# Short-convolution output projection rewritten as a plain blocked product over all eight channel chunks, with the hidden-quadrant tiles reused to hold split operands and weights

A Trainium2 kernel in Tile, reviewed for correctness before it was run.

## The reference

~~~python
import math
import jax, jax.numpy as jnp
from jax import lax
import numpy as np
D_MODEL = 1024
BATCH = 1
SEQ = 1024
DEPTH = 2
DEC_BATCH = 8
DEC_SEQ = 4
PAST_LEN = 8192
PAGE_SIZE = 128
N_MIXERS = 2
GLA_HEADS = 4
GLA_DK = D_MODEL // 2
GLA_DV = D_MODEL
GLA_DK_HEAD = GLA_DK // GLA_HEADS
GLA_DV_HEAD = GLA_DV // GLA_HEADS
GLA_GATE_RANK = 16
GLA_TAU = 16.0
GLA_CHUNK = 64
GLA_IN = 2 * GLA_DK + 2 * GLA_DV + GLA_GATE_RANK
CONV_WIDTH = 3
D_FF = 4 * D_MODEL
N_GLA = (DEPTH + 1) // 2
N_CONV = DEPTH // 2
ALPHA = (2 * DEPTH) ** 0.25
BETA = (8 * DEPTH) ** -0.25
LN_EPS = 1e-5
RMS_EPS = 1e-6
kernel_name = "gla_shortconv_hybrid_step"
def layer_norm(x, g, b):
    xf = x.astype(jnp.float32)
    mu = jnp.mean(xf, axis=-1, keepdims=True)
    var = jnp.mean(jnp.square(xf - mu), axis=-1, keepdims=True)
    return ((xf - mu) * lax.rsqrt(var + LN_EPS) * g.astype(jnp.float32) + b.astype(jnp.float32)).astype(x.dtype)
def gla_core(q, k, v, g, s0):
    bsz, t, nh, dk = q.shape
    dv = v.shape[-1]
    c = GLA_CHUNK if t % GLA_CHUNK == 0 else t
    n = t // c
    def blk(a):
        return a.reshape(bsz, n, c, nh, a.shape[-1]).transpose(0, 3, 1, 2, 4)
    q, k, v, g = blk(q), blk(k), blk(v), blk(g)
    b = jnp.cumsum(g, axis=3)
    b_last = b[..., -1:, :]
    q_dec = q * jnp.exp(b)
    k_dec = k * jnp.exp(-b)
    causal = jnp.tril(jnp.ones((c, c), dtype=bool))
    scores = jnp.where(causal, jnp.einsum('bhnid,bhnjd->bhnij', q_dec, k_dec), 0.0)
    o_intra = jnp.einsum('bhnij,bhnjv->bhniv', scores, v)
    kv = jnp.einsum('bhncd,bhncv->nbhdv', k * jnp.exp(b_last - b), v)
    decay = jnp.exp(b_last[..., 0, :]).transpose(2, 0, 1, 3)
    def step(s, inp):
        dec, kv_n = inp
        return dec[..., None] * s + kv_n, s
    s_final, s_prev = lax.scan(step, s0, (decay, kv))
    o_inter = jnp.einsum('bhncd,nbhdv->bhncv', q_dec, s_prev)
    o = (o_intra + o_inter).transpose(0, 2, 3, 1, 4).reshape(bsz, t, nh, dv)
    return o, s_final
def gla_mixer(x, s0, w_in, w_gate_up, b_gate, norm_g, w_o):
    bsz, t, _ = x.shape
    proj = x @ w_in
    q, k, v, r, gl = jnp.split(proj, [GLA_DK, 2 * GLA_DK, 2 * GLA_DK + GLA_DV, 2 * GLA_DK + 2 * GLA_DV], axis=-1)
    log_a = jax.nn.log_sigmoid((gl @ w_gate_up + b_gate).astype(jnp.float32)) / GLA_TAU
    q = q.astype(jnp.float32).reshape(bsz, t, GLA_HEADS, GLA_DK_HEAD) * (GLA_DK_HEAD ** -0.5)
    k = k.astype(jnp.float32).reshape(bsz, t, GLA_HEADS, GLA_DK_HEAD)
    v = v.astype(jnp.float32).reshape(bsz, t, GLA_HEADS, GLA_DV_HEAD)
    g = log_a.reshape(bsz, t, GLA_HEADS, GLA_DK_HEAD)
    o, s = gla_core(q, k, v, g, s0.astype(jnp.float32))
    o = o * lax.rsqrt(jnp.mean(jnp.square(o), axis=-1, keepdims=True) + RMS_EPS) * norm_g.astype(jnp.float32)
    o = o.reshape(bsz, t, GLA_DV).astype(x.dtype) * jax.nn.silu(r)
    return o @ w_o, s.astype(s0.dtype)
def conv_mixer(x, buf, w_in, w_conv, w_out):
    t = x.shape[1]
    bg, cg, h = jnp.split(x @ w_in, 3, axis=-1)
    u = cg * h
    full = jnp.concatenate([buf.astype(u.dtype), u], axis=1)
    conv = full[:, 0:t, :] * w_conv[0]
    for i in range(1, CONV_WIDTH):
        conv = conv + full[:, i:i + t, :] * w_conv[i]
    return (bg * conv) @ w_out, full[:, -(CONV_WIDTH - 1):, :].astype(buf.dtype)
def mlp(x, w_up, w_down):
    return jnp.square(jax.nn.relu(x @ w_up)) @ w_down
def trunk(x, gla_states, conv_bufs, gla_w_in, gla_w_gate_up, gla_b_gate, gla_norm_g, gla_w_o,
          conv_w_in, conv_w_conv, conv_w_out, mlp_w_up, mlp_w_down, ln1_g, ln1_b, ln2_g, ln2_b):
    new_gla, new_conv = [], []
    for i in range(DEPTH):
        j = i // N_MIXERS
        if i % N_MIXERS == 0:
            h, s = gla_mixer(x, gla_states[j], gla_w_in[j], gla_w_gate_up[j], gla_b_gate[j], gla_norm_g[j], gla_w_o[j])
            new_gla.append(s)
        else:
            h, s = conv_mixer(x, conv_bufs[j], conv_w_in[j], conv_w_conv[j], conv_w_out[j])
            new_conv.append(s)
        x = layer_norm(ALPHA * x + h, ln1_g[i], ln1_b[i])
        x = layer_norm(ALPHA * x + mlp(x, mlp_w_up[i], mlp_w_down[i]), ln2_g[i], ln2_b[i])
    return x, jnp.stack(new_gla), jnp.stack(new_conv)
def setup_inputs(seed: int = 0) -> dict:
    key = jax.random.key(seed)
    ks = jax.random.split(key, 20)
    nrm = jax.random.normal
    f32 = jnp.float32
    return {
        "x_prompt": nrm(ks[0], (BATCH, SEQ, D_MODEL), f32),
        "x_sample": nrm(ks[1], (DEC_BATCH, DEC_SEQ, D_MODEL), f32),
        "state_gla": 0.5 * nrm(ks[2], (N_GLA, DEC_BATCH, GLA_HEADS, GLA_DK_HEAD, GLA_DV_HEAD), f32),
        "state_conv": nrm(ks[3], (N_CONV, DEC_BATCH, CONV_WIDTH - 1, D_MODEL), f32),
        "gla_w_in": nrm(ks[4], (N_GLA, D_MODEL, GLA_IN), f32) * D_MODEL ** -0.5,
        "gla_w_gate_up": nrm(ks[5], (N_GLA, GLA_GATE_RANK, GLA_DK), f32) * GLA_GATE_RANK ** -0.5,
        "gla_b_gate": 0.1 * nrm(ks[6], (N_GLA, GLA_DK), f32),
        "gla_norm_g": 1.0 + 0.01 * nrm(ks[7], (N_GLA, GLA_HEADS, GLA_DV_HEAD), f32),
        "gla_w_o": nrm(ks[8], (N_GLA, GLA_DV, D_MODEL), f32) * (GLA_DV ** -0.5 * BETA),
        "conv_w_in": nrm(ks[9], (N_CONV, D_MODEL, 3 * D_MODEL), f32) * D_MODEL ** -0.5,
        "conv_w_conv": nrm(ks[10], (N_CONV, CONV_WIDTH, D_MODEL), f32) * CONV_WIDTH ** -0.5,
        "conv_w_out": nrm(ks[11], (N_CONV, D_MODEL, D_MODEL), f32) * (D_MODEL ** -0.5 * BETA),
        "mlp_w_up": nrm(ks[12], (DEPTH, D_MODEL, D_FF), f32) * D_MODEL ** -0.5,
        "mlp_w_down": nrm(ks[13], (DEPTH, D_FF, D_MODEL), f32) * (D_FF ** -0.5 * BETA),
        "ln1_g": 1.0 + 0.01 * nrm(ks[14], (DEPTH, D_MODEL), f32),
        "ln1_b": 0.01 * nrm(ks[15], (DEPTH, D_MODEL), f32),
        "ln2_g": 1.0 + 0.01 * nrm(ks[16], (DEPTH, D_MODEL), f32),
        "ln2_b": 0.01 * nrm(ks[17], (DEPTH, D_MODEL), f32),
    }
def reference(x_prompt, x_sample, state_gla, state_conv, gla_w_in, gla_w_gate_up, gla_b_gate, gla_norm_g,
              gla_w_o, conv_w_in, conv_w_conv, conv_w_out, mlp_w_up, mlp_w_down, ln1_g, ln1_b, ln2_g, ln2_b):
    weights = (gla_w_in, gla_w_gate_up, gla_b_gate, gla_norm_g, gla_w_o, conv_w_in, conv_w_conv, conv_w_out,
               mlp_w_up, mlp_w_down, ln1_g, ln1_b, ln2_g, ln2_b)
    gla0 = jnp.zeros((N_GLA, BATCH, GLA_HEADS, GLA_DK_HEAD, GLA_DV_HEAD), state_gla.dtype)
    conv0 = jnp.zeros((N_CONV, BATCH, CONV_WIDTH - 1, D_MODEL), state_conv.dtype)
    y_prompt, gla_p, conv_p = trunk(x_prompt, gla0, conv0, *weights)
    y_sample, gla_s, conv_s = trunk(x_sample, state_gla, state_conv, *weights)
    return (y_prompt, y_sample, gla_p, gla_s, conv_p, conv_s)
_drawn_inputs = setup_inputs
def setup_inputs(seed=0):
    import zlib
    import numpy as np
    out = dict(_drawn_inputs(seed))
    spreads = {}
    factors = {'gla_norm_g': 25.161, 'ln1_g': 3.602, 'ln1_b': 3.472, 'ln2_g': 3.824, 'ln2_b': 10.027}
    for name, (base, spread) in spreads.items():
        noise = np.random.default_rng([zlib.crc32(name.encode()), seed]).standard_normal(out[name].shape)
        drawn = base * np.exp(spread * noise) if base else spread * noise
        out[name] = __import__('jax').numpy.asarray(drawn.astype(out[name].dtype))
    for name, factor in factors.items():
        out[name] = (out[name] * factor).astype(out[name].dtype)
    return out
~~~

## The kernel before

This version passed the check below.

Parts that the change does not touch are left out, as marked.

~~~python
import math
from contextlib import ExitStack
import concourse.bass as bass
import concourse.tile as tile
from concourse import mybir
from concourse.masks import make_identity
from concourse._compat import with_exitstack
F32 = mybir.dt.float32
F32R = mybir.dt.float32r
U8 = mybir.dt.uint8
AF = mybir.ActivationFunctionType
ALU = mybir.AluOpType
PSUM = bass.MemoryType.PSUM
P = 128
D = 1024
KC = D // P
SEQ = 1024
NSEQ = 8
LSEQ = 4
NS = NSEQ * LSEQ
NTOK = SEQ + NS
TGS = [(0, 384), (384, 384), (768, 288)]
TT = [(t * P, P) for t in range(8)] + [(SEQ, NS)]
H = 4
DK = 128
DV = 256
RANK = 16
CH = 64
TAU = 16.0
DFF = 4096
ALPHA = 4 ** 0.25
LN_EPS = 1e-5
RMS_EPS = 1e-6
RINGW = 392
NRING = 8
KB = 1
PE_GHZ = 2.24
WARM = 8
D_VAR, D_RSTD, D_FIN = 6000, 500, 1000
NW = 4
STEP = 800
NT = 264
TH = 2 * NT
NB = 8
AHEAD = 2
UP = (1, 2, 5, 6, 3, 7, 4)
DOWN = (7, 1, 6, 4, 2, 5, 3)
# ... lines 48 to 50 left out
def hybrid_step(ctx, tc, x_prompt, x_sample, state_gla, state_conv, gla_w_in, gla_w_gate_up, gla_b_gate,
# ... lines 52 to 55 left out
    V, A, G, PE = nc.vector, nc.scalar, nc.gpsimd, nc.tensor
    count = [0]
    const = ctx.enter_context(tc.tile_pool(name="const", bufs=1))
    zp = ctx.enter_context(tc.tile_pool(name="zp", bufs=1))
    glac = ctx.enter_context(ExitStack())
    gx = glac.enter_context(tc.tile_pool(name="gx", bufs=1))
    psp = glac.enter_context(tc.tile_pool(name="psp", bufs=8, space=PSUM))
    rawp = glac.enter_context(tc.tile_pool(name="rawp", bufs=3))
    wp = glac.enter_context(tc.tile_pool(name="wp", bufs=NW))
    ringp = glac.enter_context(tc.tile_pool(name="ringp", bufs=NRING))
    small = glac.enter_context(tc.tile_pool(name="small", bufs=2))
    def nm(s):
        count[0] += 1
        return f"{s}{count[0]}"
    def ps():
        return psp.tile([P, 512], F32, tag="ps", name=nm("ps"))
    def ring():
        return ringp.tile([P, RINGW], F32, tag="ring", name=nm("ring"))
    def raw():
        return rawp.tile([P, D], F32, tag="raw", name=nm("raw"))
    ones_r = const.tile([P, P], F32R, name="ones_r")
    ident = const.tile([P, P], F32, name="ident")
    cbuf = const.tile([P, 288], F32, name="cbuf")
    make_identity(nc, ident)
    epst = {}
    for e in (LN_EPS, RMS_EPS):
        epst[e] = const.tile([P, 1], F32, name=f"eps{len(epst)}")
        V.memset(epst[e], e)
    ones_d = gx.tile([P, P], F32, name="ones_d")
    V.memset(ones_d, 1.0 / D)
    V.tensor_copy(ones_r, ones_d)
    XH = [gx.tile([P, KC, n], F32R, name=f"XH{i}") for i, (_, n) in enumerate(TGS)]
    XL = [gx.tile([P, KC, n], F32R, name=f"XL{i}") for i, (_, n) in enumerate(TGS)]
    zflat = zp.tile([P, KC * NTOK], F32, name="Z")
    Z = zflat.rearrange("p (k n) -> p k n", n=NTOK)
    ACC = [Z[:, :, t0:t0 + n] for t0, n in TGS]
    gconst = glac.enter_context(tc.tile_pool(name="gconst", bufs=1))
# ... lines 93 to 97 left out
    mask_p = gconst.tile([P, P], U8, name="mask_p")
# ... lines 99 to 102 left out
    blk = gconst.tile([NS, NSEQ], F32, name="blk")
# ... lines 104 to 109 left out
    mask_s = gconst.tile([NS, NS], U8, name="mask_s")
    V.tensor_copy(mask_s, mask_sf)
    reset = gconst.tile([P, 384 + NS], mybir.dt.bfloat16, name="reset")
# ... lines 113 to 115 left out
    sT = [gconst.tile([P, P], F32, name=f"sT{i}") for i in range(2)]
    for s_ in sT:
        V.memset(s_, 0.0)
    sTs = gconst.tile([P, NS], F32, name="sTs")
# ... lines 120 to 125 left out
    seq = gconst.tile([P, 2], F32, name="seq")
# ... lines 127 to 129 left out
    rep4 = gconst.tile([P, NS], F32, name="rep4")
# ... lines 131 to 151 left out
    def issue():
# ... lines 153 to 160 left out
        hi = wp.tile([P, D], F32R, tag="whi", name=nm("whi"))
        lo = wp.tile([P, D], F32R, tag="wlo", name=nm("wlo"))
        if centered:
            mean = small.tile([P, 1], F32, tag="wmean", name=nm("wmean"))
# ... lines 165 to 191 left out
    def need(key):
        for chain in list(later):
            while chain[1] == key and chain[2]:
                run_one(chain)
    def mm(out, w, x, start=True, stop=True):
        PE.matmul(out, w, x, start=start, stop=stop)
        cost(out.shape[-1], 4)
    def mm3(out, wh, wl, xh, xl, first, last):
        PE.matmul(out, wh, xh, start=first, stop=False)
        PE.matmul(out, wh, xl, start=False, stop=False)
        PE.matmul(out, wl, xh, start=False, stop=last)
        cost(out.shape[-1], 3)
    def proj(unit, tg):
# ... lines 205 to 211 left out
        return acc
    def accumulate(us, hs, tg, first=False, last=None):
        n = TGS[tg][1]
        z = ACC[tg]
        while last is not None and tg in waiting:
            need(("centered", waiting[0]))
        sums = [None, None]
# ... lines 219 to 254 left out
    def mean_over(src, n):
        hi = ringp.tile([P, RINGW], F32R, tag="ring", name=nm("ring"))
        lo = ringp.tile([P, RINGW], F32R, tag="ring", name=nm("ring"))
        V.tensor_copy(hi[:, :n], src[:, :n])
        V.tensor_sub(lo[:, :n], src[:, :n], f32(hi[:, :n]))
        def product():
            out = ps()
            PE.matmul(out[:, :n], ones_r, hi[:, :n], start=True, stop=False)
# ... lines 263 to 266 left out
    def layer_norm(tg, sums, pg, pb):
# ... lines 268 to 270 left out
        if tg == 2:
            V.tensor_add(cbuf, sums[0][:, :n], sums[1][:, :n])
            return
        def split():
            V.tensor_add(sums[0][:, :n], sums[0][:, :n], sums[1][:, :n])
            box["mean"] = mean_over(sums[0], n)
        def var():
            box["var"] = box["mean"]()
        def rstd():
            box["rstd"] = rstd_of(box["var"], n, LN_EPS)
        def finish(k):
            pair = z[:, k:k + 2, :]
            V.tensor_tensor(pair, pair, box["rstd"][:, :n].unsqueeze(1).to_broadcast([P, 2, n]), op=ALU.mult)
# ... lines 284 to 292 left out
    def center_next():
# ... lines 294 to 297 left out
        def total():
            need(("x", tg))
            s = box["s"] = small.tile([P, 384], F32, tag="s", bufs=1, name=nm("s"))
            G.tensor_add(s[:, :n], z[:, 0, :], z[:, 1, :])
            for k in range(2, KC):
                G.tensor_add(s[:, :n], s[:, :n], z[:, k, :])
        def split():
            box["mean"] = mean_over(box["s"], n)
        def mean():
# ... lines 307 to 358 left out
    wg2 = ringp.tile([P, RINGW], F32R, tag="ring", name="wg2")[:, :KC * 2 * RANK].rearrange("p (k r) -> p k r", k=KC)
# ... lines 360 to 368 left out
    w_gate = gconst.tile([96, H * DK], F32R, name="w_gate")
# ... lines 370 to 381 left out
    par = const.tile([P, row], F32, name="par")
# ... lines 383 to 385 left out
    gl = [gconst.tile([96, n], F32R, name=f"gl{i}") for i, (_, n) in enumerate(TGS)]
    with tc.tile_pool(name="gp", bufs=3) as gp:
        def gt(tag, shape, bufs=3, dt=F32):
            return gp.tile(shape, dt, tag=tag, bufs=bufs, name=nm(tag))
# ... lines 390 to 463 left out
        def rms(h, tg, o):
            n = TGS[tg][1]
            box = {}
            def squares():
# ... lines 468 to 470 left out
                (V if tg == 2 else G).tensor_add(box["a"][:, :n], box["a"][:, :n], box["b"][:, :n])
            def split():
                box["mean"] = mean_over(box["a"], n)
            def var():
                box["var"] = box["mean"]()
            def norm():
                rstd = rstd_of(box["var"], n, RMS_EPS, D // DV)
                for m in range(2):
# ... lines 479 to 497 left out
        def core(h, qkk, uv, dec, o):
# ... lines 499 to 548 left out
            def chunks(t, k2t, st, vt):
# ... lines 550 to 556 left out
                S = state["S"]
# ... lines 558 to 570 left out
            def sample(k2t, st, vt):
# ... lines 572 to 601 left out
                def state(j):
                    for g in range(4):
                        S = s0[j][:, g, :]
# ... lines 605 to 637 left out
        for h in range(H):
# ... lines 639 to 641 left out
            for tg in range(3):
                qkk.append(queries_keys(h, tg, bs[tg], uq, uk, dec))
                if tg == 0 and held is not None:
                    held()
                if (h, tg) == (0, 1):
# ... lines 647 to 665 left out
            def out(tg, hs=hs, uo=uo, h=h, last=last):
                accumulate(uo, hs[tg], tg, first=h == 0, last=(col["ln1g"], col["ln1b"]) if last else None)
                if tg == 2:
                    issue()
                    issue()
            for tg in range(3):
                if last and tg == 2:
                    out(0)
                    out(1)
# ... lines 675 to 683 left out
                    bs.append(gate(h + 1, tg))
            if last:
                out(2)
            else:
                held = lambda out=out: out(2)
    explog()
    for tg in range(2):
        need(("x", tg))
    glac.close()
    def pool(name, **kw):
        return tc.tile_pool(name=name, bufs=1, reuse_waits="tile", **kw)
    work = ctx.enter_context(pool("work"))
    psq = ctx.enter_context(pool("psq", space=PSUM))
    hp = ctx.enter_context(pool("hp"))
    top = ctx.enter_context(ExitStack())
    htop = top.enter_context(pool("htop"))
    z2 = work.tile([P, KC * NTOK], F32, name="Z2")
    Z2 = z2.rearrange("p (k n) -> p k n", n=NTOK)
    SB = work.tile([P, NB, 512], F32, name="SB")
    cst = cbuf[:, 0:KC * 16].rearrange("p (j s) -> p j s", s=16)
    cnew = cbuf[:, KC * 16:KC * 34].rearrange("p (j s) -> p j s", s=18)
    HQ = {}
    def quads(p_, *qs):
        for q in qs:
            HQ[q] = [p_.tile([P, TH], F32, name=nm(f"H{q}_")) for s in range(NB)]
    quads(hp, 11, 22)
    quads(htop, 21, 12)
    def two(ap):
        return ap.rearrange("p (a b) -> p a b", b=NT)
    def ps2():
        return psq.tile([P, 1024], F32, tag="ps2", bufs=4, name=nm("pq"))
    def cols(ps_):
        return ps_.rearrange("p (a b) -> p a b", b=512)[:, :, 0:NT]
    def wt():
        return work.tile([P, 512], F32, tag="raw", bufs=6, name=nm("raw"))
    def tt():
        return work.tile([P, TH], F32, tag="tt", bufs=2, name=nm("tt"))
    def big():
        return work.tile([P, 4, TH], F32, tag="big", bufs=1, name=nm("big"))
    def split(src, n, tag, bufs, p_=work):
        p_ = p_[0] if isinstance(p_, list) else p_
        hi = p_.tile([P, n], F32R, tag=tag + "h", bufs=bufs, name=nm(tag + "h"))
        lo = p_.tile([P, n], F32R, tag=tag + "l", bufs=bufs, name=nm(tag + "l"))
        w = src.shape[-1]
        A.copy(hi[:, :w], src)
        V.tensor_sub(lo[:, :w], src, f32(hi[:, :w]))
        return hi, lo
    def load(queue, dst, src, **kw):
        if len(src.shape) == 3:
            dst = dst.rearrange("p (a b) -> p a b", b=src.shape[2])
        queue.dma_start(dst, src, **kw)
    def tq(t, i, j, k):
        return t[:, i * 4 + k, j * TH:(j + 1) * TH]
    def product(out, wh, wl, bh, bl, first, last, tiles=(0, 1), at=0):
        for i, (w, b) in enumerate(((wh, bh), (wh, bl), (wl, bh))):
            for n in tiles:
                c = at + n * 512
                PE.matmul(out[:, c:c + NT], w, b[:, n * NT:(n + 1) * NT], start=first and i == 0, stop=last and i == 2)
                cost(NT, 1)
    class Unit:
        def __init__(self, quad, plan, slot, *where):
            kind, self.blocks, self.leads = plan
            self.quad, self.slot, self.where = quad, slot, where or ("w", 3)
            self.sums = kind != "raw"
            self.fresh = kind != "on"
            self.behind = in_sb.get(slot) if self.sums else None
            self.reads = in_sb[slot] if "SB" in self.blocks else None
            if self.sums:
                in_sb[slot] = self
            self.issued, self.parts, self.dst = 0, None, None
        def ready(self):
            return self.behind is None or self.behind.parts is not None
        def issue(self):
            i, b = self.issued, self.blocks[self.issued]
            self.issued += 1
            if self.dst is None:
                self.dst = SB[:, self.slot, :] if self.sums else wt()
            if b == "SB":
                self.reads.issue_all()
            src = SB[:, self.slot, :] if b == "SB" else self.quad(b)
            if i == 0 and self.fresh:
                load(nc.sync, self.dst, src)
            else:
                load(nc.gpsimd, self.dst, src, accum_op=ALU.add)
        def issue_all(self):
            while self.issued < len(self.blocks):
                self.issue()
        def split(self):
            self.issue_all()
            dst = SB[:, self.slot, :] if self.dst is None else self.dst
            self.parts = split(dst, 512, *self.where)
            return self.parts
    def last_tokens():
        n, z = TGS[2][1], ACC[2]
        room = big()
        v, y, t = (room.rearrange("p a b -> p (a b)")[:, i * n:(i + 1) * n] for i in range(3))
        box = {}
        def split_():
            box["parts"] = split(cbuf, TH, "b", 5)
        def var():
            box["var"] = ps2()[:, 0:n]
            for i, part in enumerate(box["parts"]):
                PE.matmul(box["var"], ones_r, part[:, 0:n], start=i == 0, stop=i == 1)
            cost(n, 2)
        def rstd_():
            V.tensor_scalar(v, box["var"], LN_EPS, None, op0=ALU.add)
            A.activation(y, box["var"], AF.Ln, bias=epst[LN_EPS])
            A.activation(y, y, AF.Exp, scale=-0.5)
            V.tensor_mul(t, y, y)
            V.scalar_tensor_tensor(t, t, -0.5, v, op0=ALU.mult, op1=ALU.mult)
            V.scalar_tensor_tensor(y, t, 1.5, y, op0=ALU.add, op1=ALU.mult)
        def finish(k):
            pair = z[:, k:k + 2, :]
            V.tensor_tensor(pair, pair, y.unsqueeze(1).to_broadcast([P, 2, n]), op=ALU.mult)
            for i in (k, k + 1):
                A.activation(z[:, i, :], z[:, i, :], AF.Identity, scale=par[:, col["ln1g"] + i:col["ln1g"] + i + 1],
                             bias=par[:, col["ln1b"] + i:col["ln1b"] + i + 1])
        after(("x", 2), (3000, split_), (3000, var), (3000, rstd_),
              *[(3000, lambda k=k: finish(k)) for k in range(0, KC, 2)])
    in_sb = {}
    ONE, TWO, SUM, ON1, ON2 = (11000,), (15000, 9000), (21000, 14000), (12000,), (17000, 9000)
    WUP = {1: ("raw", (11,), ONE), 2: ("raw", (12,), ONE), 5: ("sum", (21, 22), SUM), 6: ("on", (11,), ON1),
           3: ("on", (12,), ON1), 7: ("sum", (11, 21), SUM), 4: ("raw", (22,), ONE)}
    WDOWN = {7: ("raw", (11, 21), TWO), 1: ("raw", (11,), ONE), 6: ("raw", (11, "SB"), TWO), 4: ("raw", (22,), ONE),
             2: ("raw", (12,), ONE), 5: ("on", (), ()), 3: ("on", (11, 12), ON2)}
    EARLY = ("sum", (21, 22), SUM)
    ALL = ("sum", (11, 12, 21, 22), (40000, 32000, 24000, 16000))
    steps = []
    def step(prep, work_, done, n=0, units=()):
        steps.append((prep, work_, done, n * 122, units))
    def hook(fn):
        step(None, None, fn)
    def up(x, pairs, relu):
        def blocks(prod, box):
            if prod == 1:
                return [split(tq(x, 0, 0, k), TH, "b", 5) for k in range(4)]
            if prod == 2:
                return [split(tq(x, 1, 0, k), TH, "b", 5) for k in range(4)]
            if prod == 3:
                return [split(tq(x, 1, 1, k), TH, "b", 5) for k in range(4)]
            out = []
            for k in range(4):
                if prod == 7:
                    t = tt()
                    V.tensor_sub(t, tq(x, 1, 1, k), tq(x, 0, 1, k))
                else:
                    if prod == 5:
                        if k == 0:
                            box["T"] = big()
                        t = box["T"][:, k, :]
                        V.tensor_sub(t, tq(x, 0, 0, k), tq(x, 0, 1, k))
                    else:
                        t = box["T"][:, k, :]
                        if prod == 6:
                            V.tensor_add(t, t, tq(x, 1, 1, k))
                        else:
                            V.tensor_sub(t, t, tq(x, 1, 0, k))
                out.append(split(t, TH, "b", 5))
            return out
        def done(prod, s, acc):
            h11, h12, h21, h22 = (two(HQ[q][s]) for q in (11, 12, 21, 22))
            p = cols(acc)
            def final(h, sign):
                if relu:
                    A.activation(h, h, AF.Relu, scale=sign)
                    A.activation(h, h, AF.Square)
            if prod == 1:
                A.copy(h11, p)
                A.copy(h21, p)
            elif prod == 2:
                V.tensor_add(h11, h11, p)
                final(h11, 1.0)
            elif prod == 5:
                A.copy(h12, p)
                A.copy(h22, p)
            elif prod == 6:
                V.tensor_sub(h21, h21, p)
                V.tensor_add(h12, h12, h21)
            elif prod == 3:
                V.tensor_add(h12, h12, p)
                final(h12, 1.0)
            elif prod == 7:
                V.tensor_add(h21, h21, p)
                V.tensor_add(h22, h22, h21)
# ... lines 868 to 873 left out
        for prod in UP:
            for i, (s, quad) in enumerate(pairs):
                b2 = {}
                u = Unit(quad, WUP[prod], s)
                def prep(prod=prod, i=i, u=u, b2=b2):
                    b2["w"] = u.split()
                    if i == 0:
                        if prod == 1:
                            need(("ln", 0))
                        if prod == 5:
                            need(("ln", 1))
                            need(("x", 2))
                        box["b"] = blocks(prod, box)
                    b2["b"] = box["b"]
                def work_(b2=b2):
                    acc = b2["acc"] = ps2()
                    wh, wl = b2["w"]
                    for k in range(4):
                        bh, bl = b2["b"][k]
                        product(acc, wh[:, k * P:(k + 1) * P], wl[:, k * P:(k + 1) * P], bh, bl, k == 0, k == 3)
                step(prep, work_, lambda prod=prod, s=s, b2=b2: done(prod, s, b2["acc"]), 24, (u,))
            if prod in hooks:
                hook(hooks.pop(prod))
    hooks = {}
    def down(z, pairs, last, final=False):
        def block(prod, s, part=slice(0, TH)):
            h11, h12, h21, h22 = (HQ[q][s] for q in (11, 12, 21, 22))
            src = {7: h12, 1: h11, 6: h11, 4: h12, 2: h21, 5: h11, 3: h22}[prod]
            if prod == 7:
                V.tensor_sub(h12, h22, h12)
            elif prod == 6:
                V.tensor_add(h11, h11, h12)
            elif prod == 4:
                V.tensor_sub(h12, h11, h21)
            out = split(src[:, part], TH, "b", 5)
            if prod == 2:
                V.tensor_sub(h11, h11, h22)
            return out
        def done(prod, m, acc):
            p = cols(acc)
            z11, z12, z21, z22 = (two(tq(z, i, j, m)) for i in range(2) for j in range(2))
            if prod in (1, 6):
                if prod == 1 and m == 0:
                    box["R"] = big()
                r = two(box["R"][:, m, :])
            if prod == 7:
                V.tensor_sub(z21, z21, p)
                V.tensor_sub(z22, z22, p)
            elif prod == 1:
                A.copy(r, p)
                V.tensor_add(z11, z11, p)
            elif prod == 6:
                V.tensor_sub(r, r, p)
                V.tensor_add(z12, z12, r)
                V.tensor_sub(z21, z21, r)
                V.tensor_sub(z22, z22, r)
            elif prod == 4:
                V.tensor_sub(z21, z21, p)
            elif prod == 2:
                V.tensor_add(z11, z11, p)
            elif prod == 5:
                V.tensor_add(z12, z12, p)
                V.tensor_sub(z22, z22, p)
            else:
                V.tensor_add(z12, z12, p)
        def done_part(prod, j, n, acc):
            p = cols(acc)
            z12, z22 = (z[:, i * 4 + 2 * j:i * 4 + 2 * j + 2, TH + n * NT:TH + (n + 1) * NT] for i in range(2))
            V.tensor_add(z12, z12, p)
            if prod == 5:
                V.tensor_sub(z22, z22, p)
        box = {}
        n = len(pairs)
        groups = [[i] for i in range(n - 2)] + [[n - 2, n - 1]]
        def down_units(prod, g, *where):
            if prod == 3 and n == 4:
                us = [Unit(pairs[i][1], ALL, i, *where) for i in g]
            else:
                us = [Unit(pairs[i][1], WDOWN[prod], pairs[i][0], *where) for i in g]
            return us, [Unit(pairs[i][1], EARLY, pairs[i][0]) for i in g if prod == 1]
        for prod in DOWN[:5] if last else DOWN:
            accs = {}
            for g in groups:
                b2 = {}
                us, more = down_units(prod, g)
                def prep(prod=prod, g=g, b2=b2, us=us):
                    for i, u in zip(g, us):
                        b2[i] = u.split(), block(prod, pairs[i][0])
                def work_(g=g, b2=b2, accs=accs):
                    for m in range(4):
                        if 0 in g:
                            accs[m] = ps2()
                        for i in g:
                            (wh, wl), (bh, bl) = b2[i]
                            c = slice(m * P, (m + 1) * P)
                            product(accs[m], wh[:, c], wl[:, c], bh, bl, i == 0, i == n - 1)
                def finish(prod=prod, g=g, accs=accs):
                    if n - 1 in g:
                        for m in range(4):
                            done(prod, m, accs[m])
                step(prep, work_, finish, 24 * len(g), us + more)
            if prod in hooks:
                hook(hooks.pop(prod))
        if not last:
            return
        wbox = []
        for prod in DOWN[5:]:
            ws = {}
            for t in range(2):
                accs = {}
                for g in groups:
                    b2 = {}
                    us = down_units(prod, g, "r", NB, wbox)[0] if t == 0 else []
                    def prep(prod=prod, t=t, g=g, b2=b2, ws=ws, us=us):
                        if not wbox:
                            top.close()
                            wbox.append(top.enter_context(pool("wres")))
                        for i, u in zip(g, us):
                            ws[i] = u.split()
                        for i in g:
                            b2[i] = block(prod, pairs[i][0], slice(t * NT, (t + 1) * NT))
                    def work_(t=t, g=g, b2=b2, ws=ws, accs=accs):
                        for m in range(4):
                            if 0 in g and m % 2 == 0:
                                accs[m // 2] = ps2()
                            for i in g:
                                (wh, wl), (bh, bl) = ws[i], b2[i]
                                c = slice(m * P, (m + 1) * P)
                                product(accs[m // 2], wh[:, c], wl[:, c], bh, bl, i == 0, i == n - 1, (0,), m % 2 * 512)
                    def finish(prod=prod, t=t, g=g, accs=accs):
                        if n - 1 in g:
                            for j in range(2):
                                done_part(prod, j, t, accs[j])
                    step(prep, work_, finish, 12 * len(g), us)
                if (prod, t) in hooks:
                    hook(hooks.pop((prod, t)))
        def again():
            top.close()
            quads(top.enter_context(pool("htop")), 21, 12)
        if not final:
            hook(again)
    def rstd(pt, tn, p_):
        stats = p_.tile([P, 2, V.BN_STATS_DIM], F32, tag="stats", bufs=2, name=nm("stats"))
        for i in range(2):
            V.bn_stats(stats[:tn, i, :], pt[:tn, i * 512:i * 512 + 512])
        mv = p_.tile([P, V.BN_AGGR_DIM], F32, tag="mv", bufs=2, name=nm("mv"))
        V.bn_aggr(mv[:tn, :], stats[:tn, :, :])
        rs = p_.tile([P, 4], F32, tag="rs", bufs=2, name=nm("rs"))
# ... lines 1022 to 1036 left out
    HT = [(t * P, min(P, TH - t * P)) for t in range(5)]
    ybox = {}
    def norm(z, th, tiles, pg, pb):
        def front(t, box):
            t0, tn = HT[t]
# ... lines 1042 to 1066 left out
        boxes = {t: {"due": True} for t in tiles}
        todo_ = [(300, lambda: front(tiles[0], boxes[tiles[0]]))]
        for a, b in zip(tiles, (*tiles[1:], None)):
            if b is not None:
                todo_.append((3200 if a == tiles[0] else 400, lambda b=b: front(b, boxes[b])))
            todo_.append((2800, lambda a=a: back(a, boxes[a])))
        after(("ln", th), *todo_)
    def norms(z, pg, pb):
        hooks[2] = lambda: norm(z, 0, (0, 1, 2, 3, 4), pg, pb)
        hooks[3, 0] = lambda: norm(z, 1, (0, 1), pg, pb)
        hooks[3, 1] = lambda: norm(z, 1, (2, 3, 4), pg, pb)
    def start_sum(z, x):
        for k in range(KC):
            A.mul(z[:, k, :], x[:, k, :], ALPHA)
    def mlp(layer, x, z):
        wu = mlp_w_up[layer].rearrange("(k p) c -> p k c", p=P)
        wd = mlp_w_down[layer]
        hooks[6] = lambda: start_sum(z, x)
        for b in range(2):
            pu, pd = [], []
            for s in range(NB):
                c = [(b * NB + s + 16 * i) * P for i in range(2)]
                def qu(ij, c=c):
                    i, j = ij // 10 - 1, ij % 10 - 1
                    return wu[:, j * 4:j * 4 + 4, c[i]:c[i] + P]
                def qd(ij, c=c):
                    i, j = ij // 10 - 1, ij % 10 - 1
                    return wd[c[j]:c[j] + P, i * 512:i * 512 + 512]
                pu.append((s, qu))
                pd.append((s, qd))
            up(x, pu, True)
            if b == 1:
                if layer == 0:
                    norms(z, col["ln2g"], col["ln2b"])
                else:
                    hooks[2] = ending
                    hooks[3, 0] = lambda: rows_later((4, 5), 4000)
            down(z, pd, b == 1, layer == 1)
    def conv(x, z):
        cw = conv_w_in[0].rearrange("(k p) c -> p k c", p=P)
        base = {"b": 0, "c": D, "h": 2 * D}
        hooks[2] = states_in
        hooks[6] = lambda: start_sum(z, x)
        def taps(row, j, cg, hh, bg, sign):
            w = [par[:, col["conv"] + i * KC + j:col["conv"] + i * KC + j + 1] for i in range(3)]
            u = cg
            for t in range(2):
                V.tensor_mul(u[t], cg[t], hh[t])
                v = hh[t]
                A.activation(v, u[t], AF.Copy, scale=w[2])
            npr = SEQ - TH
            def add(o, i, k):
                V.scalar_tensor_tensor(o, i, w[k], o, op0=ALU.mult, op1=ALU.add)
            add(hh[0][:, 1:TH], u[0][:, 0:TH - 1], 1)
            add(hh[0][:, 2:TH], u[0][:, 0:TH - 2], 0)
            add(hh[1][:, 1:npr], u[1][:, 0:npr - 1], 1)
            add(hh[1][:, 2:npr], u[1][:, 0:npr - 2], 0)
            add(hh[1][:, 0:1], u[0][:, TH - 1:TH], 1)
            add(hh[1][:, 0:2], u[0][:, TH - 2:TH], 0)
            vs, us, st = (a.rearrange("p (s l) -> p s l", s=NSEQ) for a in (hh[1][:, npr:], u[1][:, npr:], cst[:, j, :]))
            add(vs[:, :, 1:4], us[:, :, 0:3], 1)
            add(vs[:, :, 2:4], us[:, :, 0:2], 0)
            add(vs[:, :, 0:1], st[:, :, 1:2], 1)
            add(vs[:, :, 0:2], st, 0)
            G.tensor_copy(cnew[:, j, 0:2], u[1][:, npr - 2:npr])
            G.tensor_copy(cnew[:, j, 2:].rearrange("p (s w) -> p s w", w=2), us[:, :, 2:4])
            for t in range(2):
                V.scalar_tensor_tensor(bg[t], hh[t], sign, bg[t], op0=ALU.mult, op1=ALU.mult)
        def quad_in(kind, j):
            def q(ij):
                i, k = ij // 10 - 1, ij % 10 - 1
                c = base[kind] + (j + 4 * i) * P
                return cw[:, k * 4:k * 4 + 4, c:c + P]
            return q
        def quad_out(j):
            def q(ij):
                i, k = ij // 10 - 1, ij % 10 - 1
                r = (j + 4 * k) * P
                return conv_w_out[0, r:r + P, i * 512:i * 512 + 512]
            return q
        for g in range(2):
            js = (2 * g, 2 * g + 1)
            gate = (4, 5) if g == 0 else (6, 7)
            pairs = [(gate[i], quad_in("b", j)) for i, j in enumerate(js)]
            pairs += [(i, quad_in("c", j)) for i, j in enumerate(js)]
            pairs += [(2 + i, quad_in("h", j)) for i, j in enumerate(js)]
            def rows(r, js=js, gate=gate):
                for i, j in enumerate(js):
                    q = ((11, 12), (21, 22))[r]
                    taps(r, j + 4 * r, *([HQ[a][s] for a in q] for s in (i, 2 + i, gate[i])), (1.0, -1.0)[r])
            hooks[3] = lambda rows=rows: rows(0)
            hooks[4] = lambda rows=rows: rows(1)
            up(x, pairs, False)
        hooks[1] = states
        norms(z, col["ln1g"] + KC, col["ln1b"] + KC)
        down(z, [(4 + j, quad_out(j)) for j in range(4)], True)
    def states_in():
        pc = ps2()
        for half in range(2):
            r = wt()
            hs = slice(half * 512, half * 512 + 512)
            nc.sync.dma_start(r[:2 * NSEQ, :], state_conv[0].rearrange("s w d -> (s w) d")[:, hs])
            for j in range(4):
                c = (half * 4 + j) * 16
                PE.transpose(pc[:, c:c + 16], r[:16, j * P:(j + 1) * P], ident[:16, :16])
        V.tensor_copy(cst, pc[:, :KC * 16].rearrange("p (j s) -> p j s", s=16))
    def states():
        for half in range(2):
            pc, cout = ps2(), wt()
            for j in range(4):
                PE.transpose(pc[:18, j * P:(j + 1) * P], cnew[:, half * 4 + j, :], ident)
            A.copy(cout[:18, :], pc[:18, 0:512])
            hs = slice(half * 512, half * 512 + 512)
            nc.gpsimd.dma_start(conv_p[0, 0][:, hs], cout[0:2, :])
            nc.gpsimd.dma_start(conv_s[0].rearrange("s w d -> (s w) d")[:, hs], cout[2:18, :])
    end = [zflat[:, i * D:(i + 1) * D] for i in range(6)]
    def ending():
# ... lines 1184 to 1186 left out
    def rows_later(tiles, each):
        for i, t in enumerate(tiles):
            box = []
            after(("end",), (500 + i * each, lambda t=t, box=box: box.extend(rows_out(t))),
                  (9000, lambda box=box: box[0]()), (9000, lambda box=box: box[1]()))
    def rows_out(t):
        t0, tn = TT[t]
# ... lines 1194 to 1197 left out
        for i in range(2):
            cs = slice(i * 512, i * 512 + 512)
            V.scalar_tensor_tensor(yt[:tn, cs], pt[:tn, cs], mean, end[0][:tn, cs], op0=ALU.subtract, op1=ALU.mult)
            if t >= 6:
                V.scalar_tensor_tensor(yt[:tn, cs], yt[:tn, cs], r, end[1][:tn, cs], op0=ALU.mult, op1=ALU.add)
                nc.sync.dma_start(out[:, cs], yt[:tn, cs])
        if t < 6:
            A.mul(yt[:tn, :], yt[:tn, :], r)
        return (lambda: nc.gpsimd.dma_start(yt[:tn, :], end[1][:tn, :], accum_op=ALU.add),
                lambda: nc.sync.dma_start(out, yt[:tn, :]))
    last_tokens()
    mlp(0, Z, Z2)
    conv(Z2, Z)
    mlp(1, Z, Z2)
    todo = [prep for prep, *_ in steps if prep is not None]
    at, dmas = 0, []
    for *_, ns, units in steps:
        for u in units:
            dmas += [(at - lead, u) for lead in u.leads]
        at += ns
    dmas.sort(key=lambda d: d[0])
    n_ready = n_run = at = 0
    with tc.manual_schedule(engines={nc.sync.engine, nc.gpsimd.engine}):
        for _, work_, done, ns, _ in steps:
            if work_ is not None:
                while n_ready < min(len(todo), n_run + 1 + AHEAD):
                    todo[n_ready]()
                    n_ready += 1
                for d in [d for d in dmas if d[0] <= at + ns and d[1].ready()]:
                    dmas.remove(d)
                    if d[1].issued < len(d[1].blocks):
                        d[1].issue()
                work_()
                n_run += 1
            at += ns
# ... lines 1233 to 1237 left out
_INS = ['x_prompt', 'x_sample', 'state_gla', 'state_conv', 'gla_w_in', 'gla_w_gate_up', 'gla_b_gate', 'gla_norm_g',
        'gla_w_o', 'conv_w_in', 'conv_w_conv', 'conv_w_out', 'mlp_w_up', 'mlp_w_down', 'ln1_g', 'ln1_b', 'ln2_g',
        'ln2_b']
_OUTS = [((1, 1024, 1024), 'float32'), ((8, 4, 1024), 'float32'), ((1, 1, 4, 128, 256), 'float32'),
         ((1, 8, 4, 128, 256), 'float32'), ((1, 1, 2, 1024), 'float32'), ((1, 8, 2, 1024), 'float32')]
def kernel(**inputs):
# ... lines 1244 to 1248 left out
    for name in _INS:
        a = _np.ascontiguousarray(inputs[name])
        arrays[f"in_{name}"] = a
        args.append(nc.dram_tensor(f"in_{name}", a.shape, mybir.dt.from_np(a.dtype), kind="ExternalInput").ap())
    for i, (shape, dtype) in enumerate(_OUTS):
        dt = mybir.dt.from_np(_np.dtype(dtype))
        args.append(nc.dram_tensor(f"out_{i}", shape, dt, kind="ExternalOutput").ap())
# ... lines 1256 to 1260 left out
~~~

## The change

The conv mixer's output product leaves the seven-product scheme and becomes a direct sum over eight 128-row chunks of `conv_w_out`, each still done as three float32r terms. The quadrant tiles are declared float32r, with float32 views in `HQ`, so that a finished block can be split in place into its high and low parts. For the second token half, the first half's dead quadrant tiles hold the split weights across both 264-token passes. This removes the summed-weight loads, the resident weight pool and the closing and reopening of the top pool in the conv layer.

~~~diff
--- before.py
+++ after.py
@@ -701,12 +701,13 @@
     Z2 = z2.rearrange("p (k n) -> p k n", n=NTOK)
     SB = work.tile([P, NB, 512], F32, name="SB")
     cst = cbuf[:, 0:KC * 16].rearrange("p (j s) -> p j s", s=16)
     cnew = cbuf[:, KC * 16:KC * 34].rearrange("p (j s) -> p j s", s=18)
-    HQ = {}
+    HR, HQ = {}, {}
     def quads(p_, *qs):
         for q in qs:
-            HQ[q] = [p_.tile([P, TH], F32, name=nm(f"H{q}_")) for s in range(NB)]
+            HR[q] = [p_.tile([P, TH], F32R, name=nm(f"H{q}_")) for s in range(NB)]
+            HQ[q] = [f32(h) for h in HR[q]]
     quads(hp, 11, 22)
     quads(htop, 21, 12)
     def two(ap):
         return ap.rearrange("p (a b) -> p a b", b=NT)
@@ -770,8 +771,14 @@
                 self.issue()
         def split(self):
             self.issue_all()
             dst = SB[:, self.slot, :] if self.dst is None else self.dst
+            if self.where[0] == "into":
+                hi, lo = (t[:, 0:512] for t in self.where[1:])
+                A.copy(hi, dst)
+                V.tensor_sub(lo, dst, f32(hi))
+                self.parts = hi, lo
+                return self.parts
             self.parts = split(dst, 512, *self.where)
             return self.parts
     def last_tokens():
         n, z = TGS[2][1], ACC[2]
@@ -806,9 +813,8 @@
            3: ("on", (12,), ON1), 7: ("sum", (11, 21), SUM), 4: ("raw", (22,), ONE)}
     WDOWN = {7: ("raw", (11, 21), TWO), 1: ("raw", (11,), ONE), 6: ("raw", (11, "SB"), TWO), 4: ("raw", (22,), ONE),
              2: ("raw", (12,), ONE), 5: ("on", (), ()), 3: ("on", (11, 12), ON2)}
     EARLY = ("sum", (21, 22), SUM)
-    ALL = ("sum", (11, 12, 21, 22), (40000, 32000, 24000, 16000))
     steps = []
     def step(prep, work_, done, n=0, units=()):
         steps.append((prep, work_, done, n * 122, units))
     def hook(fn):
@@ -945,12 +951,9 @@
         box = {}
         n = len(pairs)
         groups = [[i] for i in range(n - 2)] + [[n - 2, n - 1]]
         def down_units(prod, g, *where):
-            if prod == 3 and n == 4:
-                us = [Unit(pairs[i][1], ALL, i, *where) for i in g]
-            else:
-                us = [Unit(pairs[i][1], WDOWN[prod], pairs[i][0], *where) for i in g]
+            us = [Unit(pairs[i][1], WDOWN[prod], pairs[i][0], *where) for i in g]
             return us, [Unit(pairs[i][1], EARLY, pairs[i][0]) for i in g if prod == 1]
         for prod in DOWN[:5] if last else DOWN:
             accs = {}
             for g in groups:
@@ -1137,14 +1140,8 @@
                 i, k = ij // 10 - 1, ij % 10 - 1
                 c = base[kind] + (j + 4 * i) * P
                 return cw[:, k * 4:k * 4 + 4, c:c + P]
             return q
-        def quad_out(j):
-            def q(ij):
-                i, k = ij // 10 - 1, ij % 10 - 1
-                r = (j + 4 * k) * P
-                return conv_w_out[0, r:r + P, i * 512:i * 512 + 512]
-            return q
         for g in range(2):
             js = (2 * g, 2 * g + 1)
             gate = (4, 5) if g == 0 else (6, 7)
             pairs = [(gate[i], quad_in("b", j)) for i, j in enumerate(js)]
@@ -1156,11 +1153,64 @@
                     taps(r, j + 4 * r, *([HQ[a][s] for a in q] for s in (i, 2 + i, gate[i])), (1.0, -1.0)[r])
             hooks[3] = lambda rows=rows: rows(0)
             hooks[4] = lambda rows=rows: rows(1)
             up(x, pairs, False)
-        hooks[1] = states
-        norms(z, col["ln1g"] + KC, col["ln1b"] + KC)
-        down(z, [(4 + j, quad_out(j)) for j in range(4)], True)
+        conv_out(z)
+    def conv_out(z):
+        ln = col["ln1g"] + KC, col["ln1b"] + KC
+        kept = [(HR[q][s], HR[q][s + 1]) for q in (11, 21) for s in range(0, NB, 2)]
+        parts = {}
+        def block(t, k):
+            q = ((11, 12), (21, 22))[k // 4][t]
+            hi, lo = HR[q][k % 4], HR[q][4 + k % 4]
+            A.copy(hi, HQ[q][4 + k % 4])
+            V.tensor_sub(lo, HQ[q][4 + k % 4], f32(hi))
+            parts[t, k] = hi, lo
+        for t in range(2):
+            for mg in range(2):
+                ws = {}
+                for n in range(1 + t):
+                    accs = {}
+                    for k in range(KC):
+                        us = []
+                        if n == 0:
+                            rows = conv_w_out[0, k * P:(k + 1) * P, mg * 512:mg * 512 + 512]
+                            us = [Unit(lambda _, rows=rows: rows, ("raw", (0,), ONE), 0, *(("into", *kept[k]) if t else ()))]
+                        def prep(t=t, mg=mg, n=n, k=k, us=us, ws=ws):
+                            for u in us:
+                                ws[k] = u.split()
+                            if mg == 0 and n == 0:
+                                block(t, k)
+                        def work_(t=t, n=n, k=k, ws=ws, accs=accs):
+                            (wh, wl), (bh, bl) = ws[k], parts[t, k]
+                            for m in range(4):
+                                c = slice(m * P, (m + 1) * P)
+                                if t == 0:
+                                    if k == 0:
+                                        accs[m] = ps2()
+                                    product(accs[m], wh[:, c], wl[:, c], bh, bl, k == 0, k == KC - 1)
+                                else:
+                                    if k == 0 and m % 2 == 0:
+                                        accs[m // 2] = ps2()
+                                    cs = slice(n * NT, (n + 1) * NT)
+                                    product(accs[m // 2], wh[:, c], wl[:, c], bh[:, cs], bl[:, cs], k == 0,
+                                            k == KC - 1, (0,), m % 2 * 512)
+                        def finish(t=t, mg=mg, n=n, k=k, accs=accs):
+                            if k < KC - 1:
+                                return
+                            for i, acc in accs.items():
+                                if t == 0:
+                                    zi = two(tq(z, mg, 0, i))
+                                else:
+                                    zi = z[:, mg * 4 + 2 * i:mg * 4 + 2 * i + 2, TH + n * NT:TH + (n + 1) * NT]
+                                V.tensor_add(zi, zi, cols(acc))
+                        step(prep, work_, finish, 12 if t else 24, us)
+                    if (t, mg) == (0, 0):
+                        hook(states)
+                    elif (t, mg) == (0, 1):
+                        hook(lambda: norm(z, 0, (0, 1, 2, 3, 4), *ln))
+                    elif (t, mg) == (1, 1):
+                        hook(lambda n=n: norm(z, 1, ((0, 1), (2, 3, 4))[n], *ln))
     def states_in():
         pc = ps2()
         for half in range(2):
             r = wt()
~~~

## The check

The check is the build for the chip, then a run in the instruction-level simulator with its race detector on. The run must end, and the outputs must be finite and agree with the reference within bounds. The ways it can end:

A. it passes
B. a data race: two accesses to the same memory (SBUF, PSUM or DRAM) that nothing orders, a PSUM bank conflict among them
C. a semaphore race: a wait that different increments can meet, or an increment or clear that is not ordered with a wait and can change what the wait sees
D. deadlock or hang: instructions wait on each other for ever, whether the build finds the cycle, the simulator stops, or the run times out
E. NaN or inf turns up in an output or on the way
F. wrong values: finite, but they differ from the reference by more than the check allows
G. a read of memory that was never written or still holds another tile's data, or an access out of bounds
H. the build refuses the kernel: no space, an operand or instruction that the hardware rules do not allow, or a check of the builder such as low-precision accumulation
I. the chip stops the program with an error

## The review, before the run

**Tile lifetime (highest risk).** `conv(Z2, Z)` only records steps; the loop under `tc.manual_schedule` runs them later. Anything read from `HR` while steps are recorded is the object that existed before the first step ran.

- `block` reads `HR[q]` and `HQ[q]` inside `prep`, so it is late and current. `rows` and `done` are also late.
- `kept = [(HR[q][s], HR[q][s + 1]) for q in (11, 21) for s in range(0, NB, 2)]` is evaluated while recording. Quadrant 11 lives in `hp`, which stays open. Quadrant 21 lives in `htop`, inside `top`.
- `mlp(0)` ends with `down(..., last=True, final=False)`. Its `prep` runs `top.close()` and opens `wres`. Its `again` hook then runs `top.close()` and `quads(top.enter_context(pool("htop")), 21, 12)`, which rebinds `HR[21]` to new tiles.
- `kept[4]` to `kept[7]` therefore name eight tiles of a pool that was closed a whole layer earlier.

For `t == 1` and `k` = 4..7, `Unit.split` writes these tiles with `A.copy(hi, dst)` and `V.tensor_sub(lo, dst, f32(hi))`. The matmuls of both `n` passes read them, for both `mg`.

A tile is released only after all its accessors. `wres` and then the new `htop` take the space that the old tiles gave up, with `reuse_waits="tile"`. The new `HR[21]` must be written by the conv `up` product 1, `A.copy(h21, p)`. That write waits for the old tiles' release. The release waits for the `t == 1` matmuls, and those also read `parts[1, k]`, which comes from the conv results. That is a cycle, and it should be found when slots are assigned.

If the builder instead rejects use after pool close, it is a build refusal. If it tracks nothing, the old handles alias live `HR[21]`/`HR[12]` memory without ordering.

**Early preps.** With `AHEAD = 2`, `block(0, 0)` and `block(0, 1)` are emitted before the last `up` step and before `rows(1)`. They touch only quadrant 11, slots 0, 1, 4 and 5, which are final after `rows(0)`. `block(0, 4)` comes after `rows(1)`. Safe.

**Reuse of quadrant 11.** `kept[0]` covers `HR[11][0]` and `[1]`, last read at `t=0, mg=1, k=0,1`. Its rewrite is emitted before `k=6`. `kept[2]` and `kept[3]` take the low parts later still. For `mg=1`, `kept[k]` is rewritten after `n=1` has used it. Safe.

**In-place split.** `lo` has the address of its own input. The subtraction waits for `hi`, so ScalarE has already read the source. The same-index elementwise overwrite is safe.

**PSUM.** `ps2` has four two-bank tiles. `t == 0` uses all four, `t == 1` uses two and leaves two for `norm`. Each `m` starts at column 0 or 512 of its tile, so each group has its own bank, which keeps the rule of the Trainium skill's PSUM page that two groups open at once in one bank × quadrant cannot both use `first_mm`. Start and stop fall on `k == 0` and `k == KC - 1`.

**Indices.** Slot `4 + k % 4` and row `k // 4` match `taps`. Weight rows `k * P` and columns `mg * 512` match the output chunk `mg * 4 + i`. The `zi` shapes equal `cols(acc)`, [128, 2, 264]. The first two norm tiles cover 256 tokens, within the 264 finished after `n == 0`.

**Loads.** `("raw", (0,), ONE)` gives one load and no `SB` chain. About six raw tiles are in flight for six slots, and earlier splits free them.

**Hooks.** No stale entry remains; `states` and the norms are now hooked directly.

**Dtype.** Float32r tiles also receive float32 writes through `HQ`. Matmul operands are rewritten as float32r first. A verifier that looks at every writer of a tile could still object.

**Numerics.** The direct three-term sum is no worse than the old scheme.

The place to trust least is `kept`, for quadrant 21.

A 7%, B 10%, C 1%, D 42%, E 1%, F 6%, G 9%, H 23%, I 1%

Forecast: D

## The result

The version deadlocked.

~~~text
DeadlockException: Deadlock detected!
Tile bh2234_13530 (needed by I-13532, InstTensorCopy from kernel.py::729) is waiting for a slot of tag 'bh' of pool 'work' (bufs=5); all of that tag's slots are held by bh2207_13352, bh2211_13384, bh2215_13444, bh2226_13490, bh2230_13510.
Tile wh2385_14384 (needed by I-14386, InstTensorCopy from kernel.py::729) is waiting for a slot of tag 'wh' of pool 'work' (bufs=3); all of that tag's slots are held by wh2346_14224, wh2357_14266, wh2377_14328.
If the tiles on a line above must be live at the same time, raise bufs= for their tag or give some of them another tag.
  line 1306, in kernel: with tile.TileContext(nc) as tc:
~~~

## The repair

A later version passed the same check. Against the failing version:

~~~diff
--- before.py
+++ after.py
@@ -696,23 +696,22 @@
     psq = ctx.enter_context(pool("psq", space=PSUM))
     hp = ctx.enter_context(pool("hp"))
     top = ctx.enter_context(ExitStack())
     htop = top.enter_context(pool("htop"))
     z2 = work.tile([P, KC * NTOK], F32, name="Z2")
     Z2 = z2.rearrange("p (k n) -> p k n", n=NTOK)
     SB = work.tile([P, NB, 512], F32, name="SB")
     cst = cbuf[:, 0:KC * 16].rearrange("p (j s) -> p j s", s=16)
     cnew = cbuf[:, KC * 16:KC * 34].rearrange("p (j s) -> p j s", s=18)
-    HR, HQ = {}, {}
+    HQ = {}
     def quads(p_, *qs):
         for q in qs:
-            HR[q] = [p_.tile([P, TH], F32R, name=nm(f"H{q}_")) for s in range(NB)]
-            HQ[q] = [f32(h) for h in HR[q]]
+            HQ[q] = [p_.tile([P, TH], F32, name=nm(f"H{q}_")) for s in range(NB)]
     quads(hp, 11, 22)
     quads(htop, 21, 12)
     def two(ap):
         return ap.rearrange("p (a b) -> p a b", b=NT)
     def ps2():
         return psq.tile([P, 1024], F32, tag="ps2", bufs=4, name=nm("pq"))
     def cols(ps_):
         return ps_.rearrange("p (a b) -> p a b", b=512)[:, :, 0:NT]
     def wt():
@@ -766,24 +765,18 @@
                 load(nc.sync, self.dst, src)
             else:
                 load(nc.gpsimd, self.dst, src, accum_op=ALU.add)
         def issue_all(self):
             while self.issued < len(self.blocks):
                 self.issue()
         def split(self):
             self.issue_all()
             dst = SB[:, self.slot, :] if self.dst is None else self.dst
-            if self.where[0] == "into":
-                hi, lo = (t[:, 0:512] for t in self.where[1:])
-                A.copy(hi, dst)
-                V.tensor_sub(lo, dst, f32(hi))
-                self.parts = hi, lo
-                return self.parts
             self.parts = split(dst, 512, *self.where)
             return self.parts
     def last_tokens():
         n, z = TGS[2][1], ACC[2]
         room = big()
         v, y, t = (room.rearrange("p a b -> p (a b)")[:, i * n:(i + 1) * n] for i in range(3))
         box = {}
         def split_():
             box["parts"] = split(cbuf, TH, "b", 5)
@@ -1135,71 +1128,75 @@
             G.tensor_copy(cnew[:, j, 2:].rearrange("p (s w) -> p s w", w=2), us[:, :, 2:4])
             for t in range(2):
                 V.scalar_tensor_tensor(bg[t], hh[t], sign, bg[t], op0=ALU.mult, op1=ALU.mult)
         def quad_in(kind, j):
             def q(ij):
                 i, k = ij // 10 - 1, ij % 10 - 1
                 c = base[kind] + (j + 4 * i) * P
                 return cw[:, k * 4:k * 4 + 4, c:c + P]
             return q
+        def places():
+            a, b, c, d = (HQ[q] for q in (11, 22, 21, 12))
+            own.extend((a, b))
+            for q, u, v, s in ((11, c, a, 0), (12, c, a, 4), (21, d, b, 0), (22, d, b, 4)):
+                HQ[q] = u[s:s + 4] + v[s:s + 4]
+        own = []
+        hook(places)
         for g in range(2):
             js = (2 * g, 2 * g + 1)
             gate = (4, 5) if g == 0 else (6, 7)
             pairs = [(gate[i], quad_in("b", j)) for i, j in enumerate(js)]
             pairs += [(i, quad_in("c", j)) for i, j in enumerate(js)]
             pairs += [(2 + i, quad_in("h", j)) for i, j in enumerate(js)]
             def rows(r, js=js, gate=gate):
                 for i, j in enumerate(js):
                     q = ((11, 12), (21, 22))[r]
                     taps(r, j + 4 * r, *([HQ[a][s] for a in q] for s in (i, 2 + i, gate[i])), (1.0, -1.0)[r])
             hooks[3] = lambda rows=rows: rows(0)
             hooks[4] = lambda rows=rows: rows(1)
             up(x, pairs, False)
         conv_out(z)
+        def back():
+            HQ[11], HQ[22] = own
+            top.close()
+            quads(top.enter_context(pool("htop")), 21, 12)
+        hook(back)
     def conv_out(z):
         ln = col["ln1g"] + KC, col["ln1b"] + KC
-        kept = [(HR[q][s], HR[q][s + 1]) for q in (11, 21) for s in range(0, NB, 2)]
-        parts = {}
-        def block(t, k):
-            q = ((11, 12), (21, 22))[k // 4][t]
-            hi, lo = HR[q][k % 4], HR[q][4 + k % 4]
-            A.copy(hi, HQ[q][4 + k % 4])
-            V.tensor_sub(lo, HQ[q][4 + k % 4], f32(hi))
-            parts[t, k] = hi, lo
+        wbox = []
         for t in range(2):
             for mg in range(2):
                 ws = {}
                 for n in range(1 + t):
                     accs = {}
                     for k in range(KC):
-                        us = []
+                        b2, us = {}, []
                         if n == 0:
                             rows = conv_w_out[0, k * P:(k + 1) * P, mg * 512:mg * 512 + 512]
-                            us = [Unit(lambda _, rows=rows: rows, ("raw", (0,), ONE), 0, *(("into", *kept[k]) if t else ()))]
-                        def prep(t=t, mg=mg, n=n, k=k, us=us, ws=ws):
+                            us = [Unit(lambda _, rows=rows: rows, ("raw", (0,), ONE), 0, *(("r", NB, wbox) if t else ()))]
+                        def prep(t=t, n=n, k=k, us=us, ws=ws, b2=b2):
+                            if t and not wbox:
+                                top.close()
+                                wbox.append(top.enter_context(pool("wres")))
                             for u in us:
                                 ws[k] = u.split()
-                            if mg == 0 and n == 0:
-                                block(t, k)
-                        def work_(t=t, n=n, k=k, ws=ws, accs=accs):
-                            (wh, wl), (bh, bl) = ws[k], parts[t, k]
+                            h = HQ[((11, 12), (21, 22))[k // 4][t]][4 + k % 4]
+                            b2["b"] = split(h[:, n * NT:(n + 1) * NT] if t else h[:, :], TH, "b", 5)
+                        def work_(t=t, k=k, ws=ws, b2=b2, accs=accs):
+                            (wh, wl), (bh, bl) = ws[k], b2["b"]
                             for m in range(4):
                                 c = slice(m * P, (m + 1) * P)
+                                if k == 0 and (t == 0 or m % 2 == 0):
+                                    accs[m // (1 + t)] = ps2()
                                 if t == 0:
-                                    if k == 0:
-                                        accs[m] = ps2()
                                     product(accs[m], wh[:, c], wl[:, c], bh, bl, k == 0, k == KC - 1)
                                 else:
-                                    if k == 0 and m % 2 == 0:
-                                        accs[m // 2] = ps2()
-                                    cs = slice(n * NT, (n + 1) * NT)
-                                    product(accs[m // 2], wh[:, c], wl[:, c], bh[:, cs], bl[:, cs], k == 0,
-                                            k == KC - 1, (0,), m % 2 * 512)
+                                    product(accs[m // 2], wh[:, c], wl[:, c], bh, bl, k == 0, k == KC - 1, (0,), m % 2 * 512)
                         def finish(t=t, mg=mg, n=n, k=k, accs=accs):
                             if k < KC - 1:
                                 return
                             for i, acc in accs.items():
                                 if t == 0:
                                     zi = two(tq(z, mg, 0, i))
                                 else:
                                     zi = z[:, mg * 4 + 2 * i:mg * 4 + 2 * i + 2, TH + n * NT:TH + (n + 1) * NT]
                                 V.tensor_add(zi, zi, cols(acc))
~~~

## Which parts matter

Each of these was run through the same check:

- only the part of the repair at lines 1144 to 1144 (from `for g in range(2):`) of the failing version: deadlocked, as before
- the repair without its part at lines 705 to 709 (from `HR, HQ = {}, {}`) of the failing version: passed the check
- the repair without its part at lines 775 to 780 (from `if self.where[0] == "into":`) of the failing version: passed the check

## Why

**Fault.** `conv_out` is called while steps are only being recorded. Its line `kept = [(HR[q][s], HR[q][s + 1]) for q in (11, 21) for s in range(0, NB, 2)]` runs at once. For quadrant 21 it takes the eight tiles made by the first `quads(htop, 21, 12)`. The steps run later, and the first layer's steps replace those tiles. The `prep` of its last products runs `top.close()` and opens `wres`, and `again` then makes a new `htop`. So `kept[4]` to `kept[7]` name tiles of a pool that closes long before their last use.

**Cycle.** In code order the waiter comes first: the `rh`/`rl` splits into `wres`, in `down` of `mlp(0)`, `b == 1`, product 5, `t == 0`. `wres` takes the space of the closed `htop`, opened with `reuse_waits="tile"`, so its first writes wait until the old tiles are released.

The holder comes later: a tile is released after all its accessors. For the old quadrant-21 tiles these now include the `("into", *kept[k])` writes and the matmuls at `t == 1` in `conv_out`. Those matmuls need the conv results, which need `Z2`, which needs the `wres` matmuls.

**The message.** It shows the pile-up behind that wait.
- The `bh` numbers run 2207, 2211, 2215, 2226, 2230 and then the waiter 2234. Steps of four names fit `rh, rl, bh, bl`, one prep of product 5 or 3 at `t == 0`.
- With `AHEAD = 2`, three preps precede the first `work_`, which makes two `ps2()` tiles. The larger gap falls after the third tile, as it should. Its other extra names come from work not counted here.
- So groups `[0]` to `[4]` hold the five slots, because their matmuls cannot run, and group `[5]` waits.
- A step with weights under `wh` would have left its own `wh` tile stuck near those numbers. The held `wh` tiles start at 2346, so the stuck steps use the `r` tag. The `r` section of `mlp(1)` has no `wh` user after it, which leaves `mlp(0)`. Product 5 writes `wres` first.
- The `wh` line fits the conv `up` steps: three units hold their slots because their blocks queue behind the stuck `bh`, and a fourth waits.

More `bufs` would not break such a cycle, whatever the tool's hint.

**Repair.** The cure is in `conv_out`. `kept` is gone. The second half's weights go to `("r", NB, wbox)`, a pool opened inside `prep`. The blocks are looked up in `HQ` inside `prep` and split into `b` tiles. No old `htop` tile is touched after its pool closes.

`places` belongs to this design. It puts the conv results (entries 4 to 7) in the tiles of `hp`, so the new `top.close()` gives up only finished tiles. `back` restores the quadrants for `mlp(1)`. By reading, both are needed once `conv_out` closes `top`. The repair without them was not run.

**Runs.** The `places` part alone still deadlocks: `kept` is untouched. The repair without the `HR, HQ` part passes, and so does the repair without the `"into"` part. So neither the float32r declaration nor the leftover branch is enough by itself to cause the deadlock.

**Unsettled.** No run isolates `kept`. Looking up `HR[21]` inside `prep` would be a smaller change (not run). The address layout of `wres` over the old tiles is not printed, nor why the tool does not list the `rh`/`rl` wait.

## On a chip

The build stops on the deadlock, so there is no program to run on a chip. If nothing ordered the old handles, `conv_out` would write weights to addresses that may by then belong to other tiles. Whether live data would be hit depends on a layout that is not shown; this rests on the code alone.

## The review in hindsight

The forecast D was right, and the deciding step was to ask when each lookup runs: "`kept = [...]` is evaluated while recording", against the later `top.close()` and `again`. From there the review correctly derived a release that waits for later work which itself needs the space.

The flaw is the place of the first stall. The review wrote "The new `HR[21]` must be written by the conv `up` product 1" and closed the cycle there. It had just said that `wres` takes the space first, but did not carry the argument through it. The `wres` splits in `down` of `mlp(0)` come earlier in code order and already need the old tiles released, and their matmuls feed `Z2`. The numbers in the message agree with that earlier spot.

## What to carry to other kernels

When a kernel records steps and runs them later, check for every tile handle whether it is looked up while recording or while running. A handle taken early from a table that a later step rebinds, and used after that step, keeps the old tile alive, and whatever reuses its space waits for the last use of that handle. If that last use depends on the waiting work, the build deadlocks. The tags in the message may be only the queues that fill up behind the real wait, so ask which operand of the holders' consumers cannot be written.
